# A change to a kernel

A Trainium2 kernel in raw Bass for eight cores. Each change is traced through the code before it is run; then its result is given, and at the end why.

## The inputs

From the reference program:

~~~python
D_MODEL = 2048
BATCH = 1
SEQ = 512
DEPTH = 1
MIX_WIDTH = D_MODEL
GLA_HEADS = 4
GLA_DV = MIX_WIDTH // 2 // GLA_HEADS
GLA_DK = GLA_DV // 2
GLA_RANK = 16
GLA_TAU = 16.0
GLA_CHUNK = 64
ATT_HEADS = 16
ATT_HD = (MIX_WIDTH - GLA_HEADS * GLA_DV) // ATT_HEADS
DILATED_PATTERNS = ((128, 1), (512, 4), (2048, 16))
PEER_NKEYS = 128
PEER_EXPERTS = PEER_NKEYS * PEER_NKEYS
PEER_HEADS = 8
PEER_TOPK = 16
PEER_DQ = 256
PEER_TOKEN_BLOCK = 64
EPS = 1e-6
NEG = -1e30
GLA_QK = GLA_HEADS * GLA_DK
GLA_V = GLA_HEADS * GLA_DV
ATT_W = ATT_HEADS * ATT_HD
IN_SPLITS = (GLA_QK, GLA_QK, GLA_V, GLA_V, GLA_RANK, GLA_RANK, ATT_W, ATT_W, ATT_W)
IN_WIDTH = sum(IN_SPLITS)
kernel_name = "hymba_gla_dilated_peer_encoder"
_drawn_inputs = setup_inputs
def setup_inputs(seed: int = 0) -> dict:
    key = jax.random.key(seed)
    ks = jax.random.split(key, 20)
    nrm = lambda k, shape, scale: jax.random.normal(k, shape, jnp.float32) * scale
    L = DEPTH
    return {
        "x": nrm(ks[0], (BATCH, SEQ, D_MODEL), 1.0),
        "norm1_g": 1.0 + nrm(ks[1], (L, D_MODEL), 0.02),
        "w_in": nrm(ks[2], (L, D_MODEL, IN_WIDTH), D_MODEL ** -0.5),
        "gla_gate_up_f": nrm(ks[3], (L, GLA_RANK, GLA_QK), GLA_RANK ** -0.5),
        "gla_gate_bias_f": nrm(ks[4], (L, GLA_QK), 0.1),
        "gla_gate_up_b": nrm(ks[5], (L, GLA_RANK, GLA_QK), GLA_RANK ** -0.5),
        "gla_gate_bias_b": nrm(ks[6], (L, GLA_QK), 0.1),
        "gla_norm_g": 1.0 + nrm(ks[7], (L, GLA_DV), 0.02),
        "att_norm_g": 1.0 + nrm(ks[8], (L, ATT_W), 0.02),
        "w_out": nrm(ks[9], (L, MIX_WIDTH, D_MODEL), MIX_WIDTH ** -0.5),
        "norm2_g": 1.0 + nrm(ks[10], (L, D_MODEL), 0.02),
        "peer_w_q": nrm(ks[11], (L, D_MODEL, PEER_HEADS * PEER_DQ), D_MODEL ** -0.5),
        "peer_sub_keys": nrm(ks[12], (L, PEER_HEADS, 2, PEER_NKEYS, PEER_DQ // 2), (PEER_DQ // 2) ** -0.5),
        "peer_u": nrm(ks[13], (L, PEER_EXPERTS, D_MODEL), D_MODEL ** -0.5),
        "peer_v": nrm(ks[14], (L, PEER_EXPERTS, D_MODEL), 0.5),
        "final_norm_g": 1.0 + nrm(ks[15], (D_MODEL,), 0.02),
    }
def setup_inputs(seed=0):
    import zlib
    import numpy as np
    out = dict(_drawn_inputs(seed))
    spreads = {}
    factors = {}
    for name, (base, spread) in spreads.items():
        noise = np.random.default_rng([zlib.crc32(name.encode()), seed]).standard_normal(out[name].shape)
        drawn = base * np.exp(spread * noise) if base else spread * noise
        out[name] = __import__('jax').numpy.asarray(drawn.astype(out[name].dtype))
    for name, factor in factors.items():
        out[name] = (out[name] * factor).astype(out[name].dtype)
    return out
~~~

## The kernel

This version passes the check below. Parts that the changes do not touch are left out, as marked.

~~~python
from contextlib import ExitStack
import concourse.bass as bass
import numpy as np
from concourse import mybir
F32 = mybir.dt.float32
F32R = mybir.dt.float32r
U32 = mybir.dt.uint32
ALU = mybir.AluOpType
ACT = mybir.ActivationFunctionType
AX = mybir.AxisListType
CORES = 8
P = 128
# ... lines 13 to 17 left out
D = 2048
KD = D // P
HEADS, DK, DV, RANK = 4, 128, 256, 16
DVT = DV // P
ATT_HEADS, HD = 16, 64
PAIRS = ATT_HEADS // 2
NKEYS, PEER_HEADS, TOPK = 128, 8, 16
# ... lines 25 to 28 left out
LOW = -3.0e38
BLOCK = 512
# ... lines 31 to 38 left out
def places(name):
    return tuple(m for m, n in enumerate(ORDER) if n == name)
M_AV, M_GV = (places("av0"), places("av1")), (places("gv0"), places("gv1"))
M_GATE, M_GK, M_AK, M_AB, M_XT = places("gate")[0], places("gk"), places("ak"), places("ab"), places("xt")
M_GQ, M_GR0, M_GR1, M_AQ0, M_AQ1 = OWN_JOBS = (places("gq"), places("gr0"), places("gr1"), places("aq0"), places("aq1"))
OWN_BANKS = (4, 5, 4, 5, 4)
HEAD_BANKS = (3, 0, 1, 2)
M_OG, M_OA, M_Q = places("og"), places("oa"), places("q")[0]
H_END = M_OA[-1]
SPLIT = sorted([M_GATE, *M_GK, *M_AK, *M_AB, *M_XT, *M_AV[0], *M_AV[1]])
# ... lines 49 to 54 stand in the diff
TURN_Q = (M_Q + LAST,) + tuple(min(M_Q + 4 * b + 4, NTILES - 1) for b in range(1, HEAD_BLOCKS))
KEY_Q = (M_Q + LAST,) + tuple(min(M_Q + 4 * b + 5, NTILES - 1) for b in range(1, HEAD_BLOCKS))
WARM_UP = 26
EARLY_DOTS = 4
EIGHT = TOPK // 2
ROUNDS = HEAD_BLOCKS * TOPK
H_BANKS, ATT_BANKS = (0, 1), (2, 3)
N2_BANKS = (6, 7, 0, 1)
GATHERS = [("u", r) for r in range(TOPK)]
for _r in range(ROUNDS - TOPK):
    GATHERS += [("v", _r), ("u", _r + TOPK)]
GATHERS += [("v", _r) for _r in range(ROUNDS - TOPK, ROUNDS)]
C_IDN, C_FOLD = 0, P
C_N1 = 2 * P
C_N2, C_ATT, C_GLA = C_N1 + KD, C_N1 + 2 * KD, C_N1 + 2 * KD + PAIRS
C_SLOPE = C_GLA + DVT
C_EARLIER, C_LATER = C_SLOPE + PAIRS, C_SLOPE + PAIRS + TT
C_COUNT = C_LATER + TT
C_BACK = C_COUNT + TOPK
NCONST = C_BACK + 2
HALF = T // 2
BLOCK_TOKENS = 2 * OWN
# ... lines 77 to 81 left out
HALF_VALUES = AT * BLOCK
VALUES = HALF_VALUES + 2 * TT * HEADS * OWN
def bank_of(m):
    if m >= M_Q:
        return 2 + (m - M_Q) // 4 % 2
    for job, bank in zip(OWN_JOBS, OWN_BANKS):
        if m in job:
            return bank
    for job, bank in zip(M_GV, (5, 4)):
# ... lines 91 to 102 left out
RING = 9
# ... lines 104 to 111 left out
FREE_AFTER = {RING: M_AB[2], RING + 1: M_AB[2], RING + 2: M_AB[3], RING + 3: M_AB[3], PART_0: M_AB[0], PART_4: M_AB[0],
# ... lines 113 to 120 left out
def all_places():
    free, found = [(-1, p) for p in range(RING)] + [(m, p) for p, m in FREE_AFTER.items()], []
# ... lines 123 to 137 left out
class Chain:
    def __init__(self, eng, sem):
        self.eng, self.sem, self.n = eng, sem, 0
    def __call__(self, ins):
        self.after(self.mark(ins))
    def mark(self, ins):
        self.n += 1
        ins.then_inc(self.sem, 1)
        return self.n
    def after(self, n):
        self.eng.wait_ge(self.sem, n)
def layer(nc, x_t, x_tok, x_own, weights, gate_w, peer_u, peer_v, sub_keys, table, gate_up, gate_mask, gate_add, scan_mask, dist, count,
          gain_f, out):
    with ExitStack() as ctx:
        def sb(name, shape, dt=F32):
            return ctx.enter_context(nc.sbuf_tensor(name, shape, dt))
        def sem(name):
            return ctx.enter_context(nc.semaphore(name))
        psum = ctx.enter_context(nc.psum_tensor("psum", [P, 8, T], F32))
# ... lines 157 to 219 left out
        x_out, gain_f_t, gain_row = work[:, 0:1024], work[:, 1024:2048], work[0:1, 3072:5120]
# ... lines 221 to 227 left out
        tk_in, tk_cut = [tk(n).rearrange("p (c k) -> p c k", c=2) for n in (0, 1)]
        pair_sum, pair_cut = tk(2), tk(3)
        picked = tk(4, 512).rearrange("p (c a b) -> p c a b", a=TOPK, b=TOPK)
        tiny = tk(6).rearrange("p (n k) -> p n k", k=TOPK)
        val, idx, idx_f = tiny[:, 0:2], tiny[:, 2:4].bitcast(U32), tiny[:, 4:6]
        top, place, place_2, place_f = tiny[:, 6], tiny[:, 8].bitcast(U32), tiny[:, 9:11].bitcast(U32), tiny[:, 11:13]
        sel, expert_f = tiny[:, 13:15], tiny[:, 15]
        q_t = tk(7)
        experts = tk(8)[:, 0:ROUNDS].bitcast(U32)
        gates, dots, weight, gelu = [tk(8)[:, 64 * n:64 * n + 64] for n in (1, 2, 3)] + [tk(9)[:, 0:64]]
        top_exp = tk(9)[:, 64:64 + ROUNDS]
        count_up = const[:, C_COUNT:C_COUNT + TOPK]
        small = tk(9)[:, 192:208]
        ss, r2, tk_neg, tk_sum, tk_inv = small[:, 0:2], small[:, 4:5], small[:, 5:6], small[:, 6:7], small[:, 7:8]
        ss_f, r_f, unused_root = small[:, 8:10], small[:, 12:13], small[:, 13:14]
        s_raw = [sem(f"s_raw{n}") for n in range(SLOTS)]
        s_gather = [sem(f"s_gather{n}") for n in range(FIRST_ONCE)]
        s_first_hi, s_first_lo, s_gain_table = sem("s_first_hi"), sem("s_first_lo"), sem("s_gain_table")
        s_w_hi, s_w_lo, s_tile_done = sem("s_w_hi"), sem("s_w_lo"), sem("s_tile_done")
        s_table, s_gate_tables, s_att_tables, s_late_tables = [sem(n) for n in (
            "s_table", "s_gate_tables", "s_att_tables", "s_late_tables")]
        s_ones, s_act_hi, s_act_lo, s_own_x = sem("s_ones"), sem("s_act_hi"), sem("s_act_lo"), sem("s_own_x")
        s_x_square, s_x_added, s_r_sums, s_inverse, s_rms, s_r_twice = [sem(n) for n in (
            "s_x_square", "s_x_added", "s_r_sums", "s_inverse", "s_rms", "s_r_twice")]
        s_vector_step, s_scalar_step, s_pool_step = sem("s_vector_step"), sem("s_scalar_step"), sem("s_pool_step")
        s_rows_taken, s_turned, s_gq, s_gr, s_silu, s_aq_zero, s_aq = [sem(n) for n in (
            "s_rows_taken", "s_turned", "s_gq", "s_gr", "s_silu", "s_aq_zero", "s_aq")]
        s_gate_taken, s_ext, s_z, s_gate_log, s_la, s_cum, s_decay = [sem(n) for n in (
            "s_gate_taken", "s_ext", "s_z", "s_gate_log", "s_la", "s_cum", "s_decay")]
        s_v_rows, s_decayed, s_scores, s_at_copied, s_at_masked = [sem(n) for n in (
            "s_v_rows", "s_decayed", "s_scores", "s_at_copied", "s_at_masked")]
        s_weighed, s_mix, s_mix_hi, s_mix_lo, s_half_mixed, s_mixed = [sem(n) for n in (
            "s_weighed", "s_mix", "s_mix_hi", "s_mix_lo", "s_half_mixed", "s_mixed")]
        s_head_square, s_head_inverse, s_head_rms, s_gla_y = [sem(n) for n in (
            "s_head_square", "s_head_inverse", "s_head_rms", "s_gla_y")]
        s_ak_taken, s_logits, s_biased, s_max, s_probs, s_probs_turned, s_counted, s_prob_sum = [sem(n) for n in (
            "s_ak_taken", "s_logits", "s_biased", "s_max", "s_probs", "s_probs_turned", "s_counted", "s_prob_sum")]
        s_values, s_y_gained, s_y_att = sem("s_values"), sem("s_y_gained"), sem("s_y_att")
        s_att_square, s_att_sum, s_att_inverse, s_att_rms, s_att_out = [sem(n) for n in (
            "s_att_square", "s_att_sum", "s_att_inverse", "s_att_rms", "s_att_out")]
        s_residual, s_h_part, s_h_rows, s_h_turned, s_h_summed, s_h_gain, s_h_square, s_square_folded, s_n2_turned = [sem(n) for n in (
            "s_residual", "s_h_part", "s_h_rows", "s_h_turned", "s_h_summed", "s_h_gain", "s_h_square", "s_square_folded", "s_n2_turned")]
        s_n2_inverse, s_n2_rms, s_n2, s_q_rows, s_q_turned, s_q_t, s_key_scores, s_key_taken = [sem(n) for n in (
            "s_n2_inverse", "s_n2_rms", "s_n2", "s_q_rows", "s_q_turned", "s_q_t", "s_key_scores", "s_key_taken")]
# ... lines 272 to 279 stand in the diff
        def gathered(eng, g):
            n = FIRST_GATHER + g
            eng.wait_ge(s_gather[place_of(n)], 16 * uses(n))
        def buffer(n):
            p = place_of(n)
            if p >= FIRST_PART:
                part = (*PARTS, *ONCE_PARTS)[p - FIRST_PART]
                return late[:, D * part:D * (part + 1)]
            return ring[:, p] if p < RING else ring_more[:, FREED[p - RING]]
        def place_free(eng, n):
# ... lines 290 to 293 left out
            elif last < FIRST_GATHER:
# ... lines 295 to 300 left out
                elif m in SPLIT:
                    eng.wait_ge(s_w_lo, SPLIT.index(m))
                else:
                    eng.wait_ge(s_tile_done, m + 1)
            else:
                what, r = GATHERS[last - FIRST_GATHER]
                eng.wait_ge(s_dot if what == "u" else s_v_round, r + 1)
        @block.sync
        def _(sp):
            for n in range(FIRST_GATHER):
                place_free(sp, n)
# ... lines 312 to 314 left out
                elif m in M_XT:
                    src = x_tok[M_XT.index(m)]
                else:
                    src = gate_w if m == M_GATE else weights[m - sum(t < m for t in (M_GATE, *M_XT))]
# ... lines 319 to 327 stand in the diff
            link = Chain(pool, s_pool_step)
            pool.wait_ge(s_x_square, 2)
            pool.dma_start(up, gate_up).then_inc(s_gate_tables, 16)
# ... lines 331 to 334 left out
            nc.gpsimd.tensor_tensor(own_x[:, :, :], act_hi[:, :, 0:OWN].bitcast(F32), act_lo[:, :, 0:OWN].bitcast(F32), ALU.add).then_inc(s_own_x, 1)
# ... lines 336 to 340 left out
                                                pattern=[[1 - 2 * d, OWN]], channel_multiplier=2 * d - 1).then_inc(s_at_masked, 1)
            pool.wait_ge(s_mix_lo, HEADS)
            pool.dma_start(dist_t, dist).then_inc(s_att_tables, 16)
# ... lines 344 to 356 stand in the diff
            for g, (what, r) in enumerate(GATHERS):
                n = FIRST_GATHER + g
                pool.wait_ge(s_experts, r // EIGHT + 1)
# ... lines 360 to 363 left out
        def _(eng):
            link = Chain(eng, s_scalar_step)
            def split(m):
                n, w = turn_of(m), SPLIT.index(m)
# ... lines 368 to 371 left out
            def root(dst, inverted, count_of, done):
                eng.wait_ge(inverted, count_of)
                nc.scalar.activation(dst, dst, ACT.Sqrt).then_inc(done, 1)
# ... lines 375 to 382 left out
            def value_rows(b):
                eng.wait_ge(s_rms, 1)
                eng.wait_ge(s_tile_done, M_AV[b][-1] + 1)
                for s in range(AT):
                    nc.scalar.activation(vbuf[:, HALF_VALUES * b + BLOCK * s:HALF_VALUES * b + BLOCK * (s + 1)], psum[:, s], ACT.Copy, scale=r_tok[:, s:s + 1]).then_inc(s_v_rows, 1)
# ... lines 388 to 395 left out
            def gate_exps(h):
# ... lines 397 to 406 left out
                nc.scalar.activation(decay[:, n], decay[:, n], ACT.Exp, scale=1.0 / TAU).then_inc(s_decay, 1)
            def copy_at(h):
# ... lines 409 to 413 left out
                for b in range(2):
                    nc.scalar.activation(at[:, b], psum[0:OWN, HEAD_BANKS[h], HALF * b:HALF * b + P].rearrange("p (d q) -> p d q", q=OWN),
                                         ACT.Copy, scale=r_twice[0:OWN, 2 * b:2 * b + 1]).then_inc(s_at_copied, 1)
# ... lines 417 to 424 left out
            def head_rows(b):
                root(g_r[:, b:b + 1], s_head_inverse, b + 1, s_head_rms)
                eng.wait_ge(s_head_rms, b + 1)
                nc.scalar.activation(rows[:, 0:256], psum[:, bank_of(M_GV[b][0]), 0:DV], ACT.Copy, scale=g_r[:, b:b + 1]).then_inc(s_rows_taken, 1)
# ... lines 429 to 431 left out
            def top_exps(b):
                eng.wait_ge(s_top, b + 1)
                nc.scalar.activation(top_exp[:, TOPK * b:TOPK * (b + 1)], top, ACT.Exp, bias=tk_neg, scale=r2, accum_out=tk_sum).then_inc(s_top_exp, 1)
# ... lines 435 to 438 left out
            def features_hi(k):
                nc.scalar.activation(act_hi[:, k], buffer(turn_of_features(k // QUARTER))[:, BLOCK * (k % QUARTER):BLOCK * (k % QUARTER + 1)],
                                     ACT.Copy, scale=const[:, C_N1 + k:C_N1 + k + 1]).then_inc(s_act_hi, 1)
# ... lines 442 to 501 left out
            split(M_AK[0])
            value_rows(1)
            split(M_AK[1])
# ... lines 505 to 507 left out
            split(M_AK[2])
            exps(1)
            split(M_AK[3])
# ... lines 511 to 515 left out
            for a in range(ALONE, PAIRS):
                exps(a)
            root(a_r, s_att_inverse, 1, s_att_rms)
            for i in range(2):
                eng.wait_ge(s_h_rows, i + 1)
                if i:
# ... lines 522 to 529 stand in the diff
                        eng.wait_ge(s_q_turned, b) if b else eng.wait_ge(s_turned, len(OWN_JOBS) + 2)
                        nc.scalar.copy(rows[:, :], psum[:, bank_of(M_Q + 4 * b)]).then_inc(s_q_rows, 1)
                        if 1 <= b < 3:
                            top_exps(b - 1)
                    if m == TURN_Q[b]:
                        eng.wait_ge(s_q_turned, b + 1)
                        if b:
# ... lines 537 to 542 stand in the diff
                            nc.scalar.activation(n2[:, BLOCK * j:BLOCK * (j + 1)], psum[:, N2_BANKS[j]], ACT.Copy, scale=r2).then_inc(s_n2, 1)
            for b in range(HEAD_BLOCKS):
                if b < 2:
                    top_exps(2 + b)
                c = slice(TOPK * b, TOPK * (b + 1))
                eng.wait_ge(s_dot, TOPK * (b + 1))
                nc.scalar.activation(gelu[:, c], dots[:, c], ACT.Gelu).then_inc(s_gelu, 1)
            for i in range(2):
                eng.wait_ge(s_gain_spread, i + 1)
                nc.scalar.copy(gain_f_t[:, BLOCK * i:BLOCK * (i + 1)], psum[:, 2 + i]).then_inc(s_gain_rows, 1)
            eng.wait_ge(s_n2_rms, 1)
            nc.scalar.activation(unused_root, r2, ACT.Sqrt)
            for i in range(2):
                eng.wait_ge(s_v_round, ROUNDS + i)
                if i:
# ... lines 558 to 563 stand in the diff
                return [w[:, SPLIT.index(m) % 2].rearrange("p (k c) -> p k c", c=columns) for w in (w_hi, w_lo)]
            def column_tile(m):
                hi, lo = parts(m, P)
# ... lines 567 to 582 left out
            def four_columns_tile(m, q):
                hi, lo = parts(m, BLOCK)
                for i in range(QUARTER):
                    between(m, i)
                    k = QUARTER * q + i
                    for j in (3, 0, 1, 2):
                        o, c = psum[:, AB_BANKS[j], 0:SEEN], slice(P * j, P * (j + 1))
                        if k == 0:
                            pe.wait_ge((s_biased, s_counted, s_y_att, s_ak_taken)[j], ALONE)
# ... lines 592 to 595 left out
            def row_tile(m, q):
                hi, lo = parts(m, BLOCK)
# ... lines 598 to 657 left out
            def before(m):
# ... lines 659 to 693 left out
                elif m in M_OA:
                    if m == M_OA[0]:
                        pe.wait_ge(s_ak_taken, 2)
                    pe.wait_ge(s_y_gained, M_OA.index(m) + 1)
                elif M_Q <= m < M_Q + QUARTER:
                    pe.wait_ge(s_h_gain, m - M_Q + 1)
                elif m > M_Q + 4 and (m - M_Q) % 4 == 0:
                    pe.wait_ge(s_q_rows, (m - M_Q) // 4 - 1)
            def between(m, k):
# ... lines 703 to 722 left out
                elif m == M_XT[2] and k == 2:
                    turn(3)
                elif m == M_AV[1][1] and k == 1:
# ... lines 726 to 744 stand in the diff
                elif m == M_OG[2]:
                    pair_a(3)
                elif m == M_OA[2]:
                    pair_b(3)
                elif m == M_OG[3]:
                    pair_c(3)
                elif m == M_OA[3]:
                    pair_a(4)
                elif m == M_OG[4]:
                    pair_a(5)
                elif m == M_OG[5]:
                    pair_b(4)
                    pair_a(6)
                elif m == M_OG[6]:
                    pair_c(4)
                    pair_b(5)
                    pair_a(7)
                elif m == M_OG[7]:
                    pair_c(5)
                    pair_b(6)
                elif m == M_OA[4]:
                    pair_c(6)
                    pair_b(7)
                elif m == M_OA[5]:
                    pair_c(7)
                elif m == M_OA[6]:
                    pe.wait_ge(s_att_square, 1)
                    for e in range(2):
                        last = nc.tensor.matmul(psum[OWN * e:OWN * (e + 1), 5, P:P + 1], att_sq, ones[:, 0:1], start=True, stop=True)
                    last.then_inc(s_att_sum, 1)
                elif m == H_END:
                    for i in range(2):
                        turn_h(i)
            def tile(m):
                if m in SPLIT[1:]:
                    pe.wait_ge(s_w_lo, SPLIT.index(m))
# ... lines 781 to 846 left out
            def pair_b(a):
                pe.wait_ge(s_probs, a + 1)
                if a == ALONE:
                    pe.wait_ge(s_ak_taken, ALONE + 2)
# ... lines 851 to 855 left out
            def pair_c(a):
                pe.wait_ge(s_counted, a + 1)
                if a == ALONE:
                    pe.wait_ge(s_ak_taken, ALONE + 3)
# ... lines 860 to 864 left out
                def probs(s, e):
                    return prob_t[a % 2][:, P * s + OWN * e:P * s + OWN * (e + 1)]
                halves = [slice(HD * e, HD * (e + 1)) for e in range(2)]
# ... lines 868 to 875 stand in the diff
                    for s in range(AT):
                        for e, half in enumerate(halves):
                            last = nc.tensor.matmul(psum[half, 5, OWN:2 * OWN], ones[:, 0:HD], probs(s, e), start=(s == 0), stop=(s == AT - 1))
                last.then_inc(s_values, 1)
            def turn_h(i):
                pe.wait_ge(s_h_rows, i + 1)
                for f in range(4):
                    c = BLOCK * i + P * f
                    last = nc.tensor.matmul(psum[:, 6 + i, P * f:P * (f + 1)], h_rows[:, c:c + P], idn, start=True, stop=True)
                last.then_inc(s_h_turned, 1)
            def sum_h(i):
                pe.wait_ge(s_n2, 3 + i)
                nc.tensor.matmul(psum[:, H_BANKS[i]], idn, h_rows[:, BLOCK * i:BLOCK * (i + 1)], start=True, stop=False).then_inc(s_h_summed, 1)
# ... lines 889 to 894 left out
            def across_halves(sums, done):
                for i in range(2):
                    last = nc.tensor.matmul(psum[:, 4, BLOCK - 1:BLOCK], fold, sums[:, i:i + 1], start=(i == 0), stop=(i == 1))
                last.then_inc(done, 1)
# ... lines 899 to 901 left out
            pe.wait_ge(s_ones, 1)
            keep_busy(WARM_UP)
# ... lines 904 to 918 stand in the diff
                        pe.wait_ge(s_q_t, b + 1)
                        pe.wait_ge(s_late_tables, 16)
                        if b:
                            pe.wait_ge(s_key_taken, b)
                        for e in range(2):
                            for c in range(2):
                                to = 256 * (b % 2) + NKEYS * c
                                last = nc.tensor.matmul(psum[OWN * e:OWN * (e + 1), 5, to:to + NKEYS],
# ... lines 927 to 932 stand in the diff
                if m == KEY_Q[1]:
                    for i in range(2):
                        sum_h(i)
            pe.wait_ge(s_gain_f, 16)
            pe.wait_ge(s_q_rows, HEAD_BLOCKS)
            for i in range(2):
                for e in range(2):
                    c = 2 * e + i
                    last = nc.tensor.matmul(psum[OWN * e:OWN * (e + 1), 2 + i], ones[0:1, 0:OWN], gain_row[:, BLOCK * c:BLOCK * (c + 1)], start=True, stop=True)
                last.then_inc(s_gain_spread, 1)
            for g, (what, r) in enumerate(GATHERS):
                if what != "v":
                    continue
                b, k = divmod(r, TOPK)
# ... lines 947 to 950 left out
                for i in range(2):
                    for e in range(2):
                        c = 2 * e + i
                        last = nc.tensor.matmul(psum[OWN * e:OWN * (e + 1), H_BANKS[i]], spread[:, b % 2, k], v_rows[:, BLOCK * c:BLOCK * (c + 1)],
                                                start=False, stop=(r == ROUNDS - 1))
                    if i or r == ROUNDS - 1:
                        last.then_inc(s_v_round, 1)
            pe.wait_ge(s_x2_square, 2)
            across_halves(ss_f, s_x2_folded)
        @block.vector
        def _(dve):
            link = Chain(dve, s_vector_step)
            def rest(m):
                w = SPLIT.index(m)
                dve.wait_ge(s_w_hi, w)
                if m == M_GATE:
                    raw, hi = [v.rearrange("p (k c) -> p k c", c=P) for v in (buffer(turn_of(m)), w_hi[:, w % 2])]
                    for c in (16, 48):
                        last = nc.vector.tensor_tensor(hi[:, :, c:c + 16], raw[:, :, c:c + 16], hi[:, :, c:c + 16].bitcast(F32), ALU.subtract)
                        link.mark(last) if c == 16 else last.then_inc(s_w_lo, 1)
                    return
                nc.vector.tensor_tensor(w_lo[:, w % 2], buffer(turn_of(m)), w_hi[:, w % 2].bitcast(F32), ALU.subtract).then_inc(s_w_lo, 1)
            def inverse(ms, width, dst, done):
                link(nc.vector.tensor_scalar(dst, ms, 1.0 / width, EPS, ALU.mult, ALU.add))
                nc.vector.reciprocal(dst, dst).then_inc(done, 1)
# ... lines 976 to 1028 left out
            def mix_of(h):
                dve.wait_ge(s_at_masked, 4 * (h + 1))
                nc.vector.tensor_tensor(mix[0:OWN, 0:3:2], at[:, :, 0], at[:, :, 1], ALU.add).then_inc(s_mix, 1)
            def mix_low(h):
                dve.wait_ge(s_mix_hi, h + 1)
                c = slice(OWN * h, OWN * (h + 1))
                nc.vector.tensor_tensor(mix_lo[:, :, c], mix, mix_hi[:, :, c].bitcast(F32), ALU.subtract).then_inc(s_mix_lo, 1)
            def own_queries(b):
                dve.wait_ge(s_turned, 4 + b)
                for e in range(2):
                    r = slice(HD * e, HD * (e + 1))
# ... lines 1040 to 1043 left out
            def add_squares(i):
                dve.wait_ge(s_x_square, i + 1)
                link(nc.vector.tensor_tensor(sq[:, 0:2 * T], sq[:, 0:2 * T], sq[:, 2 * T:4 * T], ALU.add))
                if i:
                    link(nc.vector.tensor_tensor(sq_sum, sq_sum, sq[:, 0:T], ALU.add))
                    last = nc.vector.tensor_tensor(sq_sum, sq_sum, sq[:, T:2 * T], ALU.add)
                else:
                    last = nc.vector.tensor_tensor(sq_sum, sq[:, 0:T], sq[:, T:2 * T], ALU.add)
                last.then_inc(s_x_added, 1)
                dve.wait_ge(s_x_added, i + 1)
            def features_lo(k):
                dve.wait_ge(s_act_hi, k + 1)
                nc.vector.scalar_tensor_tensor(
                    out=act_lo[:, k], in0=buffer(turn_of_features(k // QUARTER))[:, BLOCK * (k % QUARTER):BLOCK * (k % QUARTER + 1)],
# ... lines 1058 to 1061 left out
            for i in range(QUARTER):
                dve.wait_ge(s_first_hi, i + 1)
                c = slice(BLOCK * i, BLOCK * (i + 1))
                nc.vector.tensor_tensor(w_lo[:, 0, c], buffer(turn_of(0))[:, c], w_hi[:, 0, c].bitcast(F32), ALU.subtract).then_inc(s_first_lo, 1)
            add_squares(0)
            for i in range(1, XT):
                rest(i)
                for k in range(QUARTER * i, QUARTER * (i + 1)):
                    features_lo(k)
# ... lines 1071 to 1109 stand in the diff
                dve.wait_ge(s_key_scores, b + 1)
# ... lines 1111 to 1133 stand in the diff
                dve.wait_ge(s_top_exp, b + 1)
                link(nc.vector.reciprocal(tk_inv, tk_sum))
                nc.vector.tensor_scalar(gates[:, c16], top_exp[:, c16], tk_inv, None, ALU.mult).then_inc(s_gates, 1)
# ... lines 1137 to 1145 left out
            def mixed_rows(j):
                for i in range(2):
                    dve.wait_ge(s_tile_done, M_XT[j] + 1) if i else dve.wait_ge(s_half_mixed, j + 1)
                    k = QUARTER * j + 2 * i
                    nc.vector.tensor_tensor(mixed(j)[:, BLOCK * i:BLOCK * (i + 1)].rearrange("p (k q) -> p k q", k=2),
                                            psum[:, 6 + i].rearrange("p (k q) -> p k q", k=2),
                                            across(const[:, C_N1 + k:C_N1 + k + 2], 256), ALU.mult).then_inc(s_mixed, 1)
            def head_inverse(b):
                dve.wait_ge(s_head_square, b + 1)
                inverse(g_r[:, b:b + 1], DV, g_r[:, b:b + 1], s_head_inverse)
            def gla_out(b):
                dve.wait_ge(s_turned, len(OWN_JOBS) + b + 1)
                dve.wait_ge(s_silu, 1)
                for t in range(DVT):
# ... lines 1160 to 1163 left out
                    link.mark(last) if t == 0 else last.then_inc(s_gla_y, 1)
            def take_keys(a):
                if a < ALONE:
                    dve.wait_ge(s_tile_done, M_AK[a] + 1)
                    bank = bank_of(M_AK[a])
# ... lines 1169 to 1174 left out
            def bias(a):
# ... lines 1176 to 1180 left out
                nc.vector.scalar_tensor_tensor(out=prob[a % 2], in0=dist_t, scalar=const[:, C_SLOPE + a:C_SLOPE + a + 1], in1=psum[:, 6, 0:SEEN],
                                               op0=ALU.mult, op1=ALU.add).then_inc(s_biased, 1)
                dve.wait_ge(s_biased, a + 1)
                nc.vector.tensor_reduce(negmax[:, a % 2:a % 2 + 1], prob[a % 2], AX.X, ALU.max, negate=True).then_inc(s_max, 1)
            def count_probs(a):
                dve.wait_ge(s_probs_turned, a + 1)
                if a >= 2:
                    dve.wait_ge(s_values, a - 1)
                nc.vector.tensor_tensor(prob_t[a % 2].rearrange("p (s e q) -> p s e q", e=2, q=OWN),
                                        psum[:, 7, 0:SEEN].rearrange("p (s e q) -> p s e q", e=2, q=OWN),
                                        count_t.unsqueeze(2).broadcast_to([P, AT, 2, OWN]), ALU.mult).then_inc(s_counted, 1)
            def values(a):
                dve.wait_ge(s_values, a + 1)
# ... lines 1194 to 1202 left out
                else:
                    link(nc.vector.tensor_tensor(pair_sq, y_att[:, a], y_att[:, a], ALU.mult))
                    last = nc.vector.tensor_tensor(att_sq, att_sq, pair_sq, ALU.add)
                    link(last) if a < PAIRS - 1 else last.then_inc(s_att_square, 1)
# ... lines 1207 to 1225 left out
            nc.vector.tensor_tensor(ext, ext, gadd, ALU.add).then_inc(s_ext, 1)
# ... lines 1227 to 1290 left out
            values(2)
# ... lines 1292 to 1294 left out
            values(3)
# ... lines 1296 to 1298 left out
            for a in range(ALONE, PAIRS):
# ... lines 1300 to 1304 left out
            values(4)
            count_probs(5)
            bias(7)
            values(5)
            count_probs(6)
            values(6)
            count_probs(7)
            values(7)
            dve.wait_ge(s_tile_done, M_OG[-1] + 1)
            dve.wait_ge(s_residual, 16)
            for i in range(2):
                part = x_res[:, BLOCK * i:BLOCK * (i + 1)]
                nc.vector.tensor_tensor(part, psum[:, H_BANKS[i]], part, ALU.add).then_inc(s_h_part, 1)
            dve.wait_ge(s_att_sum, 1)
            inverse(psum[:, 5, P:P + 1], ATT_HEADS * HD, a_r, s_att_inverse)
            dve.wait_ge(s_att_rms, 1)
            dve.wait_ge(s_h_part, 2)
            for i in range(2):
                dve.wait_ge(s_tile_done, H_END + 1) if i else dve.wait_ge(s_att_out, 1)
                c = slice(BLOCK * i, BLOCK * (i + 1))
                nc.vector.scalar_tensor_tensor(out=h_rows[:, c], in0=psum[:, ATT_BANKS[i]], scalar=a_r, in1=x_res[:, c],
                                               op0=ALU.mult, op1=ALU.add).then_inc(s_h_rows, 1)
# ... lines 1327 to 1334 stand in the diff
            for b in range(HEAD_BLOCKS):
                if b == 1:
                    route(3)
                for g, (what, r) in enumerate(GATHERS):
                    if what == "u" and r // TOPK == b:
# ... lines 1340 to 1345 left out
                c16 = slice(TOPK * b, TOPK * (b + 1))
                dve.wait_ge(s_gelu, b + 1)
                dve.wait_ge(s_gates, b + 1)
                link(nc.vector.tensor_tensor(weight[:, c16], gelu[:, c16], gates[:, c16], ALU.mult))
                if b >= 2:
# ... lines 1351 to 1364 stand in the diff
def quarter_tiles(w):
    n = w.shape[1] // BLOCK
    return w.reshape(4, QUARTER, P, n, BLOCK).transpose(3, 0, 2, 1, 4).reshape(n, 4, P, D)
def weight_tiles(a):
# ... lines 1369 to 1372 left out
    tiles = np.empty((NTILES, P, D), np.float32)
    tiles[list(M_GK)] = column_tiles(gk)
    tiles[list(M_AK)] = column_tiles(ak[:, :BLOCK])
    tiles[list(M_AB)] = quarter_tiles(ak[:, BLOCK:])[0]
# ... lines 1377 to 1380 left out
    tiles[[*M_OG, *M_OA]] = a["w_out"][0].reshape(KD, P, D)
    tiles[M_Q:] = quarter_tiles(a["peer_w_q"][0])[:, list(K_ORDER)].reshape(16, P, D)
    return np.ascontiguousarray(tiles[[m for m in range(NTILES) if m not in M_XT and m != M_GATE]])
def core_tables(core, a):
    place, odd = core // 2, core % 2
    time = np.arange(T)[::-1] if odd else np.arange(T)
    start = BLOCK_TOKENS * (TT - 1 - place if odd else place)
    pairs_before, pairs_later = start // 2, (T - BLOCK_TOKENS - start) // 2
    before = start - 2 * np.arange(1, pairs_before + 1)
# ... lines 1390 to 1398 left out
    earlier, after = local < start, local >= start + BLOCK_TOKENS
    mine = ~(earlier | after)
# ... lines 1401 to 1447 left out
        order, earlier, later, back, own = core_tables(c, a)
# ... lines 1449 to 1472 left out
~~~

## The check

Each version is built for the chip and then run in the instruction-level simulator with its race detector on. The run must end, and the outputs must be finite and agree with the reference within bounds. A version can fail by a data race, a semaphore race, a deadlock, NaN or inf, wrong values, a read of memory that it has not written, or a refusal by the build. The simulator fills memory that was never written with NaN and refuses most reads of bytes that still belong to an earlier tile. The race detector takes semaphore waits and drains, with what follows from them, as order. Queue order serves between TensorE's matmuls and transposes, except in the row-tile case below; on another engine it does not order a compute instruction's write after an earlier compute instruction's read, whatever the distance. It also counts as data races, when nothing orders them, two engines on one PSUM bank and 32-partition quadrant, reads included; two matmuls from different row tiles of one tiling mode into one bank and quadrant; and two Pool instructions in which different Q7 cores both read or both write the same 16 partitions, the cores being counted from each operand's start partition. A wait on an engine's compute instruction covers its earlier compute instructions. Most reads of SBUF or PSUM bytes last written under another tensor's name are refused, padding included.

## Change 1, to the kernel above

~~~diff
--- before.py
+++ after.py
@@ -49,6 +49,7 @@
 LOADS = ([("x", 0), ("w", 0)] + [(what, i) for i in range(1, XT) for what in ("w", "x")]
          + [("w", m) for m in range(XT, NTILES)])
 ALONE = len(M_AK)
+POOL_SUMS = (0, 3, 5, 6)
 AB_BANKS = (6, 7, 5, 4)
 HEAD_BLOCKS = PEER_HEADS // 2
 K_ORDER = (0, 2, 1, 3)
@@ -272,8 +273,8 @@
         s_apart, s_top, s_top_exp, s_experts, s_gates = [sem(n) for n in (
             "s_apart", "s_top", "s_top_exp", "s_experts", "s_gates")]
         s_dot, s_gelu, s_spread, s_v_round = [sem(n) for n in ("s_dot", "s_gelu", "s_spread", "s_v_round")]
-        s_x2_square, s_x2_folded, s_f_inverse, s_f_rms, s_final, s_gain_f, s_gain_spread, s_gain_rows, s_out = [sem(n) for n in (
-            "s_x2_square", "s_x2_folded", "s_f_inverse", "s_f_rms", "s_final", "s_gain_f", "s_gain_spread", "s_gain_rows", "s_out")]
+        s_x2_square, s_x2_folded, s_f_inverse, s_f_rms, s_final, s_final_2, s_gained, s_gain_f, s_gain_spread, s_gain_rows, s_out = [sem(n) for n in (
+            "s_x2_square", "s_x2_folded", "s_f_inverse", "s_f_rms", "s_final", "s_final_2", "s_gained", "s_gain_f", "s_gain_spread", "s_gain_rows", "s_out")]
         block = ctx.enter_context(nc.Block())
         def landed(eng, n):
             eng.wait_ge(s_raw[place_of(n)], 16 * uses(n))
@@ -319,9 +320,8 @@
                 sp.dma_start(buffer(n), src).then_inc(s_raw[place_of(n)], 16)
             sp.wait_ge(s_tile_done, NTILES)
             sp.dma_start(gain_row, gain_f).then_inc(s_gain_f, 16)
-            for i in range(2):
-                sp.wait_ge(s_final, i + 1)
-                sp.dma_start(out[:, BLOCK * i:BLOCK * (i + 1)], x_out[:, BLOCK * i:BLOCK * (i + 1)]).then_inc(s_out, 16)
+            sp.wait_ge(s_final, 1)
+            sp.dma_start(out[:, 0:BLOCK], x_out[:, 0:BLOCK]).then_inc(s_out, 16)
             sp.wait_ge(s_out, 32)
         @block.gpsimd
         def _(pool):
@@ -344,13 +344,13 @@
             pool.dma_start(work[:, 2560:2560 + AT * OWN], count).then_inc(s_att_tables, 16)
             pool.wait_ge(s_tile_done, M_GV[1][-1] + 1)
             pool.dma_start(x_res, x_own).then_inc(s_residual, 16)
-            for a in range(PAIRS - 1):
-                if a == ALONE:
+            for n, a in enumerate(POOL_SUMS):
+                if n == 2:
                     pool.wait_ge(s_tile_done, M_AB[2] + 1)
                     pool.dma_start(late[:, 4096:6144], sub_keys).then_inc(s_late_tables, 16)
                 pool.wait_ge(s_counted, a + 1)
-                if a:
-                    pool.wait_ge(s_values, a)
+                if n:
+                    pool.wait_ge(s_values, POOL_SUMS[n - 1] + 1)
                 p = prob_t[a % 2]
                 link(nc.gpsimd.tensor_tensor(prob_sum, p[:, 0:P], p[:, P:2 * P], ALU.add))
                 nc.gpsimd.tensor_tensor(prob_sum, prob_sum, p[:, 2 * P:3 * P], ALU.add).then_inc(s_prob_sum, 1)
@@ -522,8 +522,6 @@
                     eng.wait_ge(s_h_square, i)
                 nc.scalar.activation(junk, h_rows[:, BLOCK * i:BLOCK * (i + 1)], ACT.Square, accum_out=ss[:, i:i + 1]).then_inc(s_h_square, 1)
             for m in range(M_Q, NTILES):
-                if m == M_Q + 1:
-                    root(r2, s_n2_inverse, 1, s_n2_rms)
                 for b in range(HEAD_BLOCKS):
                     if m == M_Q + 4 * b + LAST:
                         eng.wait_ge(s_tile_done, m + 1)
@@ -537,6 +535,7 @@
                             eng.wait_ge(s_key_scores, b)
                         nc.scalar.copy(q_t, psum[:, 4, 0:256]).then_inc(s_q_t, 1)
                     if m == KEY_Q[b] and b == 0:
+                        root(r2, s_n2_inverse, 1, s_n2_rms)
                         eng.wait_ge(s_n2_rms, 1)
                         for j in range(4):
                             eng.wait_ge(s_n2_turned, j + 1)
@@ -558,6 +557,11 @@
                     eng.wait_ge(s_x2_square, i)
                 nc.scalar.activation(junk, psum[:, H_BANKS[i]], ACT.Square, accum_out=ss_f[:, i:i + 1]).then_inc(s_x2_square, 1)
             root(r_f, s_f_inverse, 1, s_f_rms)
+            eng.wait_ge(s_f_rms, 1)
+            eng.wait_ge(s_gained, 2)
+            nc.scalar.activation(x_out[:, BLOCK:2 * BLOCK], x_out[:, BLOCK:2 * BLOCK], ACT.Copy, scale=r_f).then_inc(s_final_2, 1)
+            eng.wait_ge(s_final_2, 1)
+            eng.dma_start(out[:, BLOCK:2 * BLOCK], x_out[:, BLOCK:2 * BLOCK]).then_inc(s_out, 16)
         @block.tensor
         def _(pe):
             def parts(m, columns):
@@ -726,19 +730,19 @@
                     turn(4)
                 elif m == M_AV[1][3] and k == 2:
                     turn_heads(0)
-                elif m == M_AK[1] and k == 5:
+                elif m == M_AK[1] and k == 7:
                     turn_heads(1)
                 for a in range(ALONE - 1):
                     if m == M_AK[a + 1] and k == 2 and a:
                         pair_a(a)
-                    if m == M_AK[a + 1] and k == (7 if a else 3):
+                    if m == M_AK[a + 1] and k == (7 if a else 5):
                         pair_b(a)
-                    if m == M_AK[a + 1] and k == (14 if a else 10):
+                    if m == M_AK[a + 1] and k == (14 if a else 12):
                         pair_c(a)
             def after(m):
                 if m == M_GQ[1]:
                     z(1)
-                elif m == M_AQ0[1]:
+                elif m == M_GR1[3]:
                     scores(3)
                 elif m == M_GV[1][2]:
                     pair_a(0)
@@ -868,8 +872,8 @@
                 for s in range(AT):
                     for e, half in enumerate(halves):
                         nc.tensor.matmul(psum[half, 5, 0:OWN], av[:, a // 4, s, a % 4, half], probs(s, e), start=(s == 0), stop=(s == AT - 1))
-                if a < PAIRS - 1:
-                    pe.wait_ge(s_prob_sum, a + 1)
+                if a in POOL_SUMS:
+                    pe.wait_ge(s_prob_sum, POOL_SUMS.index(a) + 1)
                     for e, half in enumerate(halves):
                         last = nc.tensor.matmul(psum[half, 5, OWN:2 * OWN], ones[:, 0:HD], prob_sum[:, OWN * e:OWN * (e + 1)], start=True, stop=True)
                 else:
@@ -904,15 +908,12 @@
             for m in range(NTILES):
                 tile(m)
                 after(m)
-                if m == M_Q + 1:
-                    pe.wait_ge(s_h_square, 2)
-                    across_halves(ss, s_square_folded)
                 for b in range(HEAD_BLOCKS):
                     if m == TURN_Q[b]:
                         pe.wait_ge(s_q_rows, b + 1)
                         if b:
                             pe.wait_ge(s_q_t, b)
-                        else:
+                        if b == 1:
                             pe.wait_ge(s_n2_inverse, 1)
                         folded(psum[:, 4]).then_inc(s_q_turned, 1)
                     if m == KEY_Q[b]:
@@ -927,6 +928,9 @@
                                                         q_t[:, OWN * (2 * e + c):OWN * (2 * e + c + 1)], keys[:, 2 * (2 * b + e) + c],
                                                         start=True, stop=True)
                         last.then_inc(s_key_scores, 1)
+                        if b == 0:
+                            pe.wait_ge(s_h_square, 2)
+                            across_halves(ss, s_square_folded)
                 if m == KEY_Q[0] + 1:
                     for j in range(4):
                         turn_n2(j)
@@ -1071,39 +1075,40 @@
                 add_squares(i)
             def apart():
                 dve.sem_inc(s_apart, 1)
-            def sixteen(*searches):
+            def best_eight(searches):
                 found = []
                 for values, cut, best, where in searches:
                     apart()
-                    found.append(link.mark(nc.vector.max(best[:, 0:8], values)))
-                removed = []
+                    found.append(link.mark(nc.vector.max(best[:, 0:EIGHT], values)))
                 for (values, cut, best, where), n in zip(searches, found):
                     link.after(n)
                     apart()
-                    removed.append(link.mark(nc.vector.match_replace(cut, best[:, 0:8], values, LOW)))
+                    last = link.mark(nc.vector.max_index(where[:, 0:EIGHT], best[:, 0:EIGHT], values))
+                link.after(last)
+            def next_eight(searches):
+                removed, found = [], []
                 for values, cut, best, where in searches:
                     apart()
-                    link.mark(nc.vector.max_index(where[:, 0:8], best[:, 0:8], values))
-                found = []
+                    removed.append(link.mark(nc.vector.match_replace(cut, best[:, 0:EIGHT], values, LOW)))
                 for (values, cut, best, where), n in zip(searches, removed):
                     link.after(n)
                     apart()
-                    found.append(link.mark(nc.vector.max(best[:, 8:16], cut)))
+                    found.append(link.mark(nc.vector.max(best[:, EIGHT:TOPK], cut)))
                 for (values, cut, best, where), n in zip(searches, found):
                     link.after(n)
                     apart()
-                    last = link.mark(nc.vector.max_index(where[:, 8:16], best[:, 8:16], cut))
+                    last = link.mark(nc.vector.max_index(where[:, EIGHT:TOPK], best[:, EIGHT:TOPK], cut))
                 link.after(last)
             def expert_ids(b, c):
-                c8 = slice(EIGHT * c, EIGHT * (c + 1))
-                link.mark(nc.vector.tensor_single_scalar(place_2[:, 0, c8], place[:, c8], 4, ALU.logical_shift_right))
-                link(nc.vector.tensor_single_scalar(place_2[:, 1, c8], place[:, c8], TOPK - 1, ALU.bitwise_and))
+                c8, n = slice(EIGHT * c, EIGHT * (c + 1)), EIGHT * (c + 1)
+                link.mark(nc.vector.tensor_single_scalar(place_2[:, 0, c8], place[:, c8], 3 + c, ALU.logical_shift_right))
+                link(nc.vector.tensor_single_scalar(place_2[:, 1, c8], place[:, c8], n - 1, ALU.bitwise_and))
                 link(nc.vector.tensor_copy(place_f[:, :, c8], place_2[:, :, c8]))
-                by_place = [P, 2, EIGHT, TOPK]
-                link(nc.vector.tensor_tensor(picked[:, :, c8], place_f[:, :, c8].unsqueeze(3).broadcast_to(by_place),
-                                             count_up.unsqueeze(1).unsqueeze(1).broadcast_to(by_place), ALU.is_equal))
-                link(nc.vector.tensor_tensor(picked[:, :, c8], picked[:, :, c8], idx_f.unsqueeze(2).broadcast_to(by_place), ALU.mult))
-                link(nc.vector.tensor_reduce(sel[:, :, c8], picked[:, :, c8], AX.X, ALU.add))
+                by_place = [P, 2, EIGHT, n]
+                link(nc.vector.tensor_tensor(picked[:, :, c8, 0:n], place_f[:, :, c8].unsqueeze(3).broadcast_to(by_place),
+                                             count_up[:, 0:n].unsqueeze(1).unsqueeze(1).broadcast_to(by_place), ALU.is_equal))
+                link(nc.vector.tensor_tensor(picked[:, :, c8, 0:n], picked[:, :, c8, 0:n], idx_f[:, :, 0:n].unsqueeze(2).broadcast_to(by_place), ALU.mult))
+                link(nc.vector.tensor_reduce(sel[:, :, c8], picked[:, :, c8, 0:n], AX.X, ALU.add))
                 link(nc.vector.scalar_tensor_tensor(out=expert_f[:, c8], in0=sel[:, 0, c8], scalar=float(NKEYS), in1=sel[:, 1, c8], op0=ALU.mult, op1=ALU.add))
                 nc.vector.tensor_copy(experts[:, TOPK * b + EIGHT * c:TOPK * b + EIGHT * (c + 1)], expert_f[:, c8]).then_inc(s_experts, 1)
             def route(b):
@@ -1111,23 +1116,33 @@
                 c16 = slice(TOPK * b, TOPK * (b + 1))
                 nc.vector.tensor_copy(tk_in.rearrange("p c k -> p (c k)"), psum[:, 5, 256 * (b % 2):256 * (b % 2) + 256]).then_inc(s_key_taken, 1)
                 dve.wait_ge(s_key_taken, b + 1)
-                sixteen(*((tk_in[:, c], tk_cut[:, c], val[:, c], idx[:, c]) for c in range(2)))
+                searches = [(tk_in[:, c], tk_cut[:, c], val[:, c], idx[:, c]) for c in range(2)]
+                best_eight(searches)
+                link.mark(nc.vector.tensor_copy(idx_f[:, :, 0:EIGHT], idx[:, :, 0:EIGHT]))
+                few = pair_cut[:, 0:EIGHT * EIGHT]
+                link(nc.vector.tensor_tensor(few.rearrange("p (a b) -> p a b", b=EIGHT), val[:, 0, 0:EIGHT].unsqueeze(2).broadcast_to([P, EIGHT, EIGHT]),
+                                             val[:, 1, 0:EIGHT].unsqueeze(1).broadcast_to([P, EIGHT, EIGHT]), ALU.add))
+                if b:
+                    dve.wait_ge(s_top_exp, b)
+                apart()
+                link(nc.vector.max(top[:, 0:EIGHT], few))
+                apart()
+                link(nc.vector.max_index(place[:, 0:EIGHT], top[:, 0:EIGHT], few))
+                expert_ids(b, 0)
+                if b == 0:
+                    dve.wait_ge(s_square_folded, 1)
+                    inverse(psum[:, 4, BLOCK - 1:BLOCK], D, r2, s_n2_inverse)
+                next_eight(searches)
+                link.mark(nc.vector.tensor_copy(idx_f[:, :, EIGHT:TOPK], idx[:, :, EIGHT:TOPK]))
                 link(nc.vector.tensor_tensor(pair_sum.rearrange("p (a b) -> p a b", b=TOPK), val[:, 0].unsqueeze(2).broadcast_to([P, TOPK, TOPK]),
                                              val[:, 1].unsqueeze(1).broadcast_to([P, TOPK, TOPK]), ALU.add))
-                if b:
-                    dve.wait_ge(s_top_exp, b)
-                link.mark(nc.vector.tensor_copy(idx_f, idx))
-                for c in range(2):
-                    values = pair_cut if c else pair_sum
-                    c8 = slice(EIGHT * c, EIGHT * (c + 1))
-                    if c:
-                        apart()
-                        link(nc.vector.match_replace(pair_cut, top[:, 0:EIGHT], pair_sum, LOW))
-                    apart()
-                    link(nc.vector.max(top[:, c8], values))
-                    apart()
-                    link(nc.vector.max_index(place[:, c8], top[:, c8], values))
-                    expert_ids(b, c)
+                apart()
+                link(nc.vector.match_replace(pair_cut, top[:, 0:EIGHT], pair_sum, LOW))
+                apart()
+                link(nc.vector.max(top[:, EIGHT:TOPK], pair_cut))
+                apart()
+                link(nc.vector.max_index(place[:, EIGHT:TOPK], top[:, EIGHT:TOPK], pair_cut))
+                expert_ids(b, 1)
                 if b == 0:
                     dve.wait_ge(s_n2_rms, 1)
                 nc.vector.tensor_scalar(tk_neg, top[:, 0:1], -1.0, r2, ALU.mult, ALU.mult).then_inc(s_top, 1)
@@ -1327,8 +1342,6 @@
             for i in range(2):
                 for e in range(2):
                     gained_h(i, e)
-            dve.wait_ge(s_square_folded, 1)
-            inverse(psum[:, 4, BLOCK - 1:BLOCK], D, r2, s_n2_inverse)
             for b in range(2):
                 route(b)
             dve.wait_ge(s_n2, 4)
@@ -1351,14 +1364,16 @@
                     dve.wait_ge(s_v_round, TOPK * (b - 1))
                 nc.vector.tensor_tensor(spread[:, b % 2], fold[:, 0:OWN].unsqueeze(1).broadcast_to([P, TOPK, OWN]),
                                         across(weight[:, c16], OWN), ALU.mult).then_inc(s_spread, 1)
+            dve.wait_ge(s_gain_rows, 2)
+            for i in range(2):
+                c = slice(BLOCK * i, BLOCK * (i + 1))
+                dve.wait_ge(s_x2_square, i + 1)
+                nc.vector.tensor_tensor(x_out[:, c], psum[:, H_BANKS[i]], gain_f_t[:, c], ALU.mult).then_inc(s_gained, 1)
             dve.wait_ge(s_x2_folded, 1)
             inverse(psum[:, 4, BLOCK - 1:BLOCK], D, r_f, s_f_inverse)
             dve.wait_ge(s_f_rms, 1)
-            dve.wait_ge(s_gain_rows, 2)
-            for i in range(2):
-                c = slice(BLOCK * i, BLOCK * (i + 1))
-                nc.vector.scalar_tensor_tensor(out=x_out[:, c], in0=psum[:, H_BANKS[i]], scalar=r_f, in1=gain_f_t[:, c],
-                                               op0=ALU.mult, op1=ALU.mult).then_inc(s_final, 1)
+            dve.wait_ge(s_gained, 1)
+            nc.vector.tensor_scalar(x_out[:, 0:BLOCK], x_out[:, 0:BLOCK], r_f, None, ALU.mult).then_inc(s_final, 1)
 def column_tiles(w):
     n = w.shape[1] // P
     return w.reshape(KD, P, n, P).transpose(2, 1, 0, 3).reshape(n, P, D)
~~~

### Trace

1. The diff, hunk by hunk.
 - `POOL_SUMS = (0, 3, 5, 6)`: new constant.
 - Semaphores `s_final_2` and `s_gained` added.
 - SP: stores only columns 0:512 of `out`.
 - Pool: sums probabilities for four pairs; the `sub_keys` load moves to n == 2.
 - ACT: `root(r2...)` moves from M_Q+1 to KEY_Q[0]; ACT scales and stores the second half of `x_out`.
 - PE: `turn_heads(1)` and pair 0 move by two k; `scores(3)` moves to after M_GR1[3]; `pair_c` takes Pool's sum only for POOL_SUMS; `across_halves(ss, ...)` moves behind the first key scores.
 - DVE: top-16 search split into `best_eight` and `next_eight`; `expert_ids` with width 8 or 16; the inverse of r2 moves into `route(0)`; the final gain precedes the norm.

2. Pool sums. ALONE is `len(M_AK)`, 4 by the indices used. Trips: n=0 a=0 waits `s_counted` 1; n=1 a=3 waits 4 and `s_values` 1; n=2 a=5 waits 6 and `s_values` 4; n=3 a=6 waits 7 and `s_values` 6. `prob_sum` was last read by PE's matmul for the previous member, whose completion is that `s_values`. PE waits `POOL_SUMS.index(a) + 1`, so 1, 2, 3, 4, equal to Pool's increments. Could `prob_t[1]` be overwritten while Pool reads a=5? `count_probs(7)` waits `s_values` 6, which follows `s_prob_sum` 3. Closed.

3. Pairs 1, 2, 4 and 7 take the other branch: four s steps for each e into `psum[half, 5, OWN:2*OWN]`, start at s == 0. The value groups in columns 0:OWN of that bank have ended by then, so clearing bits costs nothing; the e halves are separate quadrants. No Pool read exists for those pairs, so `s_values` alone guards `prob_t`.

4. Could Pool's later `sub_keys` load deadlock? It waits for M_AB[2], before a=5. `pair_a(4)` runs after M_OA[3] and `pair_c(5)` after M_OG[7]; the placing of M_AB among them is in an omitted line, but the old code already needed M_AB[2] before sum 4, which is earlier in the chain. The keys matmul still waits `s_late_tables` 16. Closed.

5. PE shifts. In M_AK[1], `pair_b(0)` runs at k=5, `turn_heads(1)` at 7, `pair_c(0)` at 12: the old order, inside the 16 k steps. `scores(3)` has its waits and the tile order in omitted lines; no printed line places it before what it needs.

6. The r2 chain, with LAST read as 3. PE at M_Q+3 waits `s_q_rows` 1, turns into bank 4, waits `s_q_t` 1, writes key scores, then waits `s_h_square` 2 and writes bank 4 column 511. ACT copies `q_t` before any r2 wait, then meets `root(r2, s_n2_inverse, 1, ...)`. DVE's `route(0)` needs `s_key_scores` 1, finishes eight experts, waits `s_square_folded` 1 and inverts. Does this close a cycle? PE's fold needs ACT's earlier squares and, through the waits ahead of it on PE, ACT's copies behind `s_q_rows` 1 and `s_q_t` 1, which come before ACT's root; DVE needs PE's fold; ACT's root needs DVE; DVE's later `s_n2_rms` needs ACT. Linear, no cycle.

7. Bank 4 conflicts. ACT's `q_t` read is over before the fold, through `s_q_t` 1. DVE's read of column 511 ends before the next turn into bank 4, since b == 1 waits `s_n2_inverse` 1, and `inverse` increments on the reciprocal after a linked read. ACT's next read needs `s_q_turned` 2. Intervening tiles use banks 2 and 3, turns of n2 use 6, 7, 0, 1. Closed.

8. Onward: ACT at M_Q+7 runs `top_exps(0)`, needing `s_top` 1. DVE reaches it after `s_n2_rms`, which ACT gave at M_Q+3. PE at M_Q+8 needs `s_q_rows` 2, given before `top_exps(0)`. No deadlock.

9. Search arithmetic. `best_eight` gives sorted top 8 and places for both c. A pair at ranks (a, b) is beaten or equalled by (a+1)(b+1)-1 others, so the best eight sums have a, b below 8. `few` is 64 wide, place = 8a+b; shift 3+0 and mask 7 decode it. For c=1, shift 4 and mask 15 decode 256 places. `match_replace` on `pair_sum` removes the same eight values, since the additions are identical. Shapes [P,2,8,8] and [P,2,8,16] agree.

10. DVE ordering. `idx_f` is marked and the next `link` waits for the higher count, so both are done. `few` is in `pair_cut`; its readers are linked before `match_replace` rewrites it. `next_eight` waits for each removal before reading `tk_cut`, and its closing `link.after(last)` precedes reading val and idx 8:16. `idx_f` 8:16 is written and covered by the link of `pair_sum` before `expert_ids(b, 1)` reads it. `top` is rewritten only after `s_top_exp` b. The unlinked `experts` copy reads `expert_f`, whose same columns are rewritten only after later waits on DVE, which cover it. The unread part of `picked` 8:16 for c=0 is never read.

11. Final part. DVE waits `s_gain_rows` 2 and `s_x2_square` 1, reads bank 0 while ACT squares bank 1. The Trainium skill's PSUM page says collisions are per bank and quadrant, so different banks are clean. Bank 1 waits `s_x2_square` 2. PE's fold goes to bank 4.

12. ACT waits `s_f_rms` 1 and `s_gained` 2, scales columns 512:1024, waits `s_final_2` 1, then starts the store from its queue, a legal HWDGE issuer. DVE waits `s_f_rms` and `s_gained` 1 and scales 0:512; SP waits `s_final` 1. `s_out` gets 16 from each store and only 32 is awaited, which only both can meet. `x_out` is now written while ACT's second square writes `junk`; where `junk` lies is in an omitted line, so no overlap can be shown.

13. Weighing. Every printed chain closes: the r2 loop is linear, bank 4 is guarded by `s_n2_inverse`, and the reduced pair set is exact. The riskiest new access is DVE's read of bank 4 column 511 between two turns, closed by `if b == 1: pe.wait_ge(s_n2_inverse, 1)`. The hidden spots include `scores(3)` and the place of `junk`. The forecast is a pass.

Verdict before the run: it passes the check (chance of passing: 77 in 100).

### Result

The version passed the check. It also gave the right result on a Trainium2 chip.

## Why change 1 passed

A near version failed with a data race:

~~~text
PsumBankConflict: PSUM bank conflict (core 0): Activation READ(psum) and the earlier DVE READ(psum) both use PSUM bank 0, partitions 0-31, and nothing orders them: the earlier instruction is DVE instruction #511 and engine Activation is only synchronized with DVE instructions through #510.
Prior Instruction I-4553 : DVE TensorTensor wait:S[s_v_round]>=64 out=[dt.float32@work_set:[[6656, 128], [1, 512]]] in=[dt.float32@psum_set:[[4096, 128], [1, 512]], dt.float32@work_set+1024:[[6656, 128], [1, 512]]] op=AluOpType.mult  update:S[s_gained]++1
[cut]
~~~

From that version to this one:

~~~diff
--- before.py
+++ after.py
@@ -1368,5 +1368,5 @@
             for i in range(2):
                 c = slice(BLOCK * i, BLOCK * (i + 1))
-                dve.wait_ge(s_v_round, ROUNDS + i)
+                dve.wait_ge(s_x2_square, i + 1)
                 nc.vector.tensor_tensor(x_out[:, c], psum[:, H_BANKS[i]], gain_f_t[:, c], ALU.mult).then_inc(s_gained, 1)
             dve.wait_ge(s_x2_folded, 1)
~~~

The place where the near version broke is the end, where VectorE multiplies each finished PSUM bank by the final gain while ScalarE squares the same banks. The PSUM page of the Trainium skill makes two engines on one bank and quadrant a collision, two reads included, and the message reports a breach of that rule.

The line `dve.wait_ge(s_x2_square, i + 1)` keeps it right. ScalarE's square of bank 0 gives the first increment, so VectorE takes bank 0 only when ScalarE has left it. ScalarE may then be reading bank 1, which is a different bank. VectorE takes bank 1 after the second increment.

The near version waited for `s_v_round` at `ROUNDS + i`, that is 64 and 65. Those counts order VectorE after the matmuls only. ScalarE waits for the same counts, so both engines were released onto bank 0 together. The message names that pair: an Activation read and the DVE `TensorTensor` waiting `S[s_v_round]>=64` and updating `s_gained`, both on bank 0.

In the version before change 1 the gain multiply came after `dve.wait_ge(s_x2_folded, 1)`, and the fold waited for `s_x2_square` 2, so both squares were over. Change 1 moved the multiply ahead of that wait, and the new wait replaces its protection.

The trace in hindsight. Step 11 decided it: bank 0 is read by VectorE "while ACT squares bank 1", and the wait for `s_x2_square` 1 guarantees that ACT has left bank 0.

Step 3 is false in "four s steps": Pool's two adds cover 0:P, P:2P and 2P:3P, so `AT` is three. Its conclusion stands.

Step 13 ranks the bank 4 read as riskiest; the near run's fault is in the gain multiply instead.

Step 5 rested on left-out lines for `scores(3)`, step 6 on `LAST` read as 3, and step 12 on the unseen place of `junk`. The pass settles, for the simulator's check, that none of the three fails; the separate chip result was also right.

To carry over. When a change lets one engine read a PSUM bank earlier, beside another engine that also reads it, check that its wait counts the other reader's completion on that bank, not only the producer's.
